# A change to a kernel

A Trainium2 kernel in raw Bass. Each change is traced through the code before it is run; then its result is given, and at the end why.

## The inputs

From the reference program:

~~~python
D_MODEL = 1024
BATCH = 1
SEQ = 128
DEPTH = 1
DEC_BATCH = 1
DEC_SEQ = 1024
PAST_LEN = 256
GRID_W = 64
A_HEADS = 4
A_HEAD_DIM = 64
A_WIDTH = A_HEADS * A_HEAD_DIM
CHUNK = 128
POOL_WINDOWS = (2, 4, 8, 16)
POOL_GROUP = 64
B_WIDTH = len(POOL_WINDOWS) * POOL_GROUP
C_HEADS = 8
QK_NOPE = 64
QK_ROPE = 32
V_DIM = 64
Q_LORA = 384
KV_LORA = 256
C_WIDTH = C_HEADS * V_DIM
MIX_WIDTH = A_WIDTH + B_WIDTH + C_WIDTH
ROPE_AXIS = QK_ROPE // 2
ROPE_THETA = 10000.0
Q_BLOCK = 128
ATTN_SCALE = (QK_NOPE + QK_ROPE) ** -0.5
OFF_U = 0
OFF_V = OFF_U + A_WIDTH
OFF_P = OFF_V + A_WIDTH
OFF_CQ = OFF_P + B_WIDTH
OFF_CKV = OFF_CQ + Q_LORA
OFF_KR = OFF_CKV + KV_LORA
PROJ_COLS = OFF_KR + QK_ROPE
N_EXPERTS = 16
EXPERT_FF = 1024
EC_CAPACITY = 2
NORM_EPS = 1e-6
kernel_name = "hybrid_diffusion_ec_mla_step"
_drawn_inputs = setup_inputs
def setup_inputs(seed: int = 0) -> dict:
    key = jax.random.key(seed)
    ks = jax.random.split(key, 26)
    f32 = jnp.float32
    def nrm(k, shape, scale):
        return jax.random.normal(k, shape, f32) * scale
    return {
        "x_prompt": nrm(ks[0], (BATCH, SEQ, D_MODEL), 1.0),
        "x_sample": nrm(ks[1], (DEC_BATCH, DEC_SEQ, D_MODEL), 1.0),
        "cache_ckv": nrm(ks[2], (DEC_BATCH, DEPTH, PAST_LEN, KV_LORA), 1.0),
        "cache_krope": nrm(ks[3], (DEC_BATCH, DEPTH, PAST_LEN, QK_ROPE), 1.0),
        "c": nrm(ks[4], (DEC_BATCH, D_MODEL), 1.0),
        "c_ctx": nrm(ks[5], (D_MODEL,), 1.0),
        "w_ada": nrm(ks[6], (DEPTH, D_MODEL, 6 * D_MODEL), 0.5 * D_MODEL ** -0.5),
        "b_ada": nrm(ks[7], (DEPTH, 6 * D_MODEL), 0.01),
        "norm1_g": 1.0 + nrm(ks[8], (DEPTH, D_MODEL), 0.05),
        "norm2_g": 1.0 + nrm(ks[9], (DEPTH, D_MODEL), 0.05),
        "w_in": nrm(ks[10], (DEPTH, D_MODEL, PROJ_COLS), D_MODEL ** -0.5),
        "w_s": nrm(ks[11], (DEPTH, A_HEADS, CHUNK, CHUNK), CHUNK ** -0.5),
        "b_s": 1.0 + nrm(ks[12], (DEPTH, A_HEADS, CHUNK), 0.1),
        "w_pool": nrm(ks[13], (DEPTH, len(POOL_WINDOWS), POOL_GROUP, POOL_GROUP), POOL_GROUP ** -0.5),
        "pool_scale": 1.0 + nrm(ks[14], (DEPTH, B_WIDTH), 0.1),
        "q_norm_g": 1.0 + nrm(ks[15], (DEPTH, Q_LORA), 0.05),
        "w_qb": nrm(ks[16], (DEPTH, Q_LORA, C_HEADS * (QK_NOPE + QK_ROPE)), Q_LORA ** -0.5),
        "kv_norm_g": 1.0 + nrm(ks[17], (DEPTH, KV_LORA), 0.05),
        "w_kvb": nrm(ks[18], (DEPTH, KV_LORA, C_HEADS * (QK_NOPE + V_DIM)), KV_LORA ** -0.5),
        "w_out": nrm(ks[19], (DEPTH, MIX_WIDTH, D_MODEL), MIX_WIDTH ** -0.5),
        "w_router": nrm(ks[20], (DEPTH, D_MODEL, N_EXPERTS), D_MODEL ** -0.5),
        "w_e1": nrm(ks[21], (DEPTH, N_EXPERTS, D_MODEL, EXPERT_FF), D_MODEL ** -0.5),
        "w_e3": nrm(ks[22], (DEPTH, N_EXPERTS, D_MODEL, EXPERT_FF), D_MODEL ** -0.5),
        "w_e2": nrm(ks[23], (DEPTH, N_EXPERTS, EXPERT_FF, D_MODEL), EXPERT_FF ** -0.5),
        "final_norm_g": 1.0 + nrm(ks[24], (D_MODEL,), 0.05),
    }
def setup_inputs(seed=0):
    import zlib
    import numpy as np
    out = dict(_drawn_inputs(seed))
    spreads = {}
    factors = {'cache_ckv': 8.0,
     'cache_krope': 8.0,
     'b_ada': 4.416,
     'norm2_g': 5.258,
     'b_s': 4.629,
     'pool_scale': 4.017,
     'q_norm_g': 8.0}
    for name, (base, spread) in spreads.items():
        noise = np.random.default_rng([zlib.crc32(name.encode()), seed]).standard_normal(out[name].shape)
        drawn = base * np.exp(spread * noise) if base else spread * noise
        out[name] = __import__('jax').numpy.asarray(drawn.astype(out[name].dtype))
    for name, factor in factors.items():
        out[name] = (out[name] * factor).astype(out[name].dtype)
    return out
~~~

## The kernel

This version passes the check below. Parts that the changes do not touch are left out, as marked.

~~~python
from contextlib import ExitStack
import numpy as np
import concourse.bass as bass
from concourse import mybir
ALU = mybir.AluOpType
ACT = mybir.ActivationFunctionType
F32 = mybir.dt.float32
U32 = mybir.dt.uint32
AX_X = mybir.AxisListType.X
P = 128
D = 1024
KD = D // P
NS, NPR = 1024, 128
T = NS + NPR
NT = T // P
# ... lines 16 to 20 left out
HEADS, NOPE, ROPE, VD = 8, 64, 32, 64
# ... lines 22 to 25 left out
NE, FF = 16, 1024
# ... lines 27 to 30 left out
EPS = 1e-6
# ... lines 32 to 36 left out
PICKED = T + 1124
V_N1, V_N2, V_C, V_PS, V_QN, V_KN, V_ROWS = 0, 8, 16, 32, 34, 37, 39
def tables():
    eye_ones = np.concatenate([np.eye(P), np.ones((P, P))], 1).astype(np.float32)
    inv = np.zeros((P, 2, FLAT), np.float32)
    for g, w in enumerate((2, 4, 8, 16)):
# ... lines 43 to 47 left out
    axis = ROPE // 2
    freq = (1.0 / (10000.0 ** (np.arange(0, axis, 2, dtype=np.float32) / axis))).astype(np.float32)
# ... lines 50 to 53 left out
    for r in range(ROPE):
        ang = pos[r // axis] * freq[r % 8]
        cos[r, :NS] = np.cos(ang)
        sin[r, :NS] = np.sin(ang) * (-1.0 if r % axis < 8 else 1.0)
# ... lines 58 to 66 left out
def plan_jobs():
    jobs = [("vecs", "D"), ("w_s", "D")]
    jobs += [("h", g, k, "DA"[k % 2]) for g in range(3) for k in range(KD)]
    jobs += [("ada", 0, "D"), ("mod", 0, "D")]
    jobs += [("va", t, "A") for t in range(NT)]
    jobs += [("u", 0, g, "A") for g in range(3)]
    jobs += [("ada", 1, "D"), ("u", 1, 0, "A"), ("mod", 1, "D")] + [("g1", c, hf, "D") for c in range(2) for hf in range(2)]
    jobs += [("u", 1, g, "A") for g in (1, 2)]
    pin = [("pin", m, g, "D") for m in range(2) for g in range(3)]
    jobs += [("ada", 2, "D"), pin[0], ("mod", 2, "D")] + pin[1:]
    latent = [("ckv", m, g, "D") for g in range(3) for m in range(2)]
    latent += [("cq", m, g, "D") for g in range(3) for m in range(3)] + [("kr", 0, "D")]
    gates = [("gate", m, g, "D") for m in range(2) for g in range(3)]
    for n, job in enumerate(latent):
        jobs.append(job)
        if n and latent[n - 1][:2] in (("ckv", 1), ("cq", 2)):
            jobs.append(("sskv" if latent[n - 1][0] == "ckv" else "ssq", latent[n - 1][2], "D"))
        if job[0] == "cq" and gates:
            jobs.append(gates.pop(0))
    jobs += [("kr", g, "D") for g in (1, 2)]
    jobs += [("pool", m, g, "A") for m in range(2) for g in range(3)]
    jobs += [("cache_c", "D"), ("cache_r", "D"), ("new", "D")]
    return jobs
def build(nc, x_prompt, x_sample, cache_ckv, cache_krope, c, c_ctx, w_ada, b_ada, norm1_g, norm2_g,
          w_in, w_s, b_s, w_pool, pool_scale, q_norm_g, w_qb, kv_norm_g, w_kvb, w_out, w_router,
          w_e1, w_e3, w_e2, final_norm_g, eye_ones, inv_count, q_rope, k_rope, flip_count,
          y_prompt, y_sample, new_ckv, new_krope):
    JOBS = plan_jobs()
    NUM = {j[:-1]: n for n, j in enumerate(JOBS)}
    OUT = [sum(j[-1] == JOBS[n][-1] for j in JOBS[:n + 1]) for n in range(len(JOBS))]
    ctx = ExitStack()
    with ctx:
        def sb(name, shape, dt=F32):
            return ctx.enter_context(nc.sbuf_tensor(name, shape, dt))
        def sem(name):
            return ctx.enter_context(nc.semaphore(name))
        ps = ctx.enter_context(nc.psum_tensor("ps", [P, 8, 512], F32))
        bank = [ps[:, b, :] for b in range(8)]
        wreg = sb("wreg", [P, 24576])
# ... lines 106 to 108 left out
        def view(region, at, *dims):
            n = int(np.prod(dims))
            v = region[:, at:at + n]
            if len(dims) == 2:
                return v.rearrange("p (a b) -> p a b", a=dims[0])
            if len(dims) == 3:
                return v.rearrange("p (a b c) -> p a b c", a=dims[0], b=dims[1])
            return v
        w_in_sb = view(wreg, 0, KD, COLS)
        ada_ring = [view(wreg, 11520 + s * 2048, 2048) for s in range(RING)]
        pin = view(wreg, 11520, 2, FLAT)
        win_sum = [view(wreg, 13888 + s * FLAT, FLAT) for s in range(4)]
        cqT = view(wreg, 18624, 3, T)
        q_mul = view(wreg, 22080, T)
        kr_mul = view(wreg, 23232, T)
        qT = view(wreg, 0, 2, T)
        kT = view(wreg, 2304, 2, ALLK)
        v_sb = view(wreg, 5120, 11, P)
        new_out = view(wreg, 6528, KVL + NOPE)
        cache_c = view(wreg, 6848, 2, KVL)
        cache_r = view(wreg, 7360, 2, P)
        w_out_sb = view(wreg, 8192, KD, D)
        x_again = [view(wreg, 16384 + s * D, D) for s in range(2)]
        x2 = [view(wreg, 18432 + s * D, D) for s in range(2)]
        x2n = [view(wreg, 20480 + s * D, D) for s in range(2)]
# ... lines 134 to 140 stand in the diff
        wq_raw = view(hreg, 7680, 3, 2 * QK)
        wq = view(hreg, 8256, 3, 2, P)
        h2T = hT
        y_rows = [view(hreg, s * D, D) for s in range(2)]
        x2_p = view(hreg, 2048, D)
        pick_p = view(hreg, 3072, PSLOTS)
        pick_gate = view(hreg, 3328, PSLOTS)
        pick_gate_T = view(hreg, 3584, 2, P)
        diag_idx = view(hreg, 3840, PSLOTS)
        final_row = view(hreg, 4096, D)
        ypT = view(hreg, YPT, KD, PSLOTS)
        y_p = [view(hreg, 7168 + s * D, D) for s in range(2)]
        diag_gate = view(hreg, 7168, PSLOTS)
        x_sb = view(mreg, 0, NT, D)
# ... lines 155 to 158 left out
        x_rows = [view(mreg, s * D, D) for s in range(2)]
# ... lines 160 to 164 left out
        fin_squares = [view(mreg, s * D, D) for s in range(2)]
# ... lines 166 to 177 left out
        picked = view(creg, PICKED, NE)
# ... lines 179 to 188 left out
        g1_rows = sb("g1_rows", [P, 2, D])
# ... lines 190 to 201 left out
        pick_s = sb("pick_s", [P, NE], U32)
        idx_g = [sb(f"idx_g{s}", [P, 1], U32) for s in range(2)]
        idx_s = sb("idx_s", [P, 1], U32)
        ss_x, rs_x, rx = stat[:, 0:9], stat[:, 9:18], stat[:, 18:27]
        a_max, a_neg, a_sum, a_rec = (stat[:, 28 + 4 * s:32 + 4 * s] for s in range(4))
        ss2, rs2 = stat[:, 44:46], stat[:, 46:48]
        x2_dram = nc.dram_tensor("x2_rows", [NS, D], F32, kind="Internal").ap()
        xn_dram = nc.dram_tensor("xn_rows", [NS, D], F32, kind="Internal").ap()
        def tok_rows(sample, prompt, t):
            return sample[0, t * P:(t + 1) * P, :] if t < NT - 1 else prompt[0]
# ... lines 212 to 244 left out
            "flip_in", "list_ok", "flip_mm", "turned_ok", "merged", "picks_mm", "picks_ok", "r_step"))
        diag_ok, row_mm, onehot_ok, xp_mm, xp_ok, turn_mm, pgt_ok, x2p_in = (sem(s) for s in (
            "diag_ok", "row_mm", "onehot_ok", "xp_mm", "xp_ok", "turn_mm", "pgt_ok", "x2p_in"))
        xp_put, yp_mm, yp_out, prompt_mm, prompt_ok = (sem(s) for s in (
            "xp_put", "yp_mm", "yp_out", "prompt_mm", "prompt_ok"))
        w1_in = [sem(f"w1_in{s}") for s in range(2)]
        w3_in = [sem(f"w3_in{s}") for s in range(2)]
        w2_in = [sem(f"w2_in{s}") for s in range(2)]
        idx_ok, sidx_ok = sem("idx_ok"), sem("sidx_ok")
        rows_in = [sem(f"rows_in{s}") for s in range(2)]
        h_mm, silu_ok, hid_ok, y_mm, y_out, tr_mm, tr_out = (sem(s) for s in (
# ... lines 256 to 265 stand in the diff
            if JOBS[n][0] == "ada":
                eng.wait_ge(ada_mm, (JOBS[n][1] + 1) * KD)
            else:
                eng.wait_ge(job_mm, sum(j[0] != "ada" for j in JOBS[:n + 1]))
        block = ctx.enter_context(nc.Block())
        @block.sync
        def _(sp):
            sp.dma_start(const[:], eye_ones).then_inc(const_in, 16)
            for row, src, n in ((V_N1, norm1_g[0], 8), (V_N2, norm2_g[0], 8), (V_C, c[0], 8), (V_C + 8, c_ctx, 8),
                                (V_PS, pool_scale[0], 2), (V_QN, q_norm_g[0], 3), (V_KN, kv_norm_g[0], 2)):
                sp.dma_start(vecs[row:row + n, :], src.rearrange("(n p) -> n p", p=P)).then_inc(vecs_in, 16)
            sp.dma_start(ws_raw, w_s[0].rearrange("h p q -> p h q")).then_inc(ws_in, 16)
            for t in range(NT):
                sp.dma_start(x_sb[:, t, :], tok_rows(x_sample, x_prompt, t)).then_inc(x_in[t], 16)
# ... lines 280 to 293 left out
            for s, (a, z) in enumerate(((OFF_V, OFF_P), (0, OFF_V), (OFF_P, COLS))):
# ... lines 295 to 331 left out
            for t in range(2):
                sp.dma_start(x_again[t], tok_rows(x_sample, x_prompt, t)).then_inc(xa_in[t], 16)
# ... lines 334 to 347 left out
            for t in range(NT):
                s = t % 2
                sp.wait_ge(x2_ok, t + 1)
                if t < NT - 1:
                    sp.dma_start(x2_dram[t * P:(t + 1) * P, :], x2[s]).then_inc(x2_st[s], 16)
                if t + 2 < NT:
                    sp.dma_start(x_again[s], tok_rows(x_sample, x_prompt, t + 2)).then_inc(xa_in[s], 16)
# ... lines 355 to 362 left out
            sp.dma_start(x2_p, x2[0]).then_inc(x2p_in, 16)
            sp.dma_start(final_row, final_norm_g.rearrange("(a d) -> a d", a=1).to_broadcast([P, D])).then_inc(frow_in, 16)
# ... lines 365 to 370 left out
                sp.dma_start(w2[s], w_e2[0, 0, s * 512:(s + 1) * 512, :].rearrange(
                    "(k p) f -> p k f", p=P)).then_inc(w2_in[s], 16)
            with sp.Fori(0, NE - 1) as e:
                for s in range(2):
                    sp.wait_ge(h_mm, e * 16 + 8 * s + 8)
                    sp.dma_start(w1[s], w_e1[0, bass.ds(e + 1, 1), :, s * 512:(s + 1) * 512].rearrange(
                        "e (k p) f -> p (e k) f", p=P)).then_inc(w1_in[s], 16)
                    sp.dma_start(w3[s], w_e3[0, bass.ds(e + 1, 1), :, s * 512:(s + 1) * 512].rearrange(
                        "e (k p) f -> p (e k) f", p=P)).then_inc(w3_in[s], 16)
                sp.wait_ge(y_mm, e * 8 + 8)
# ... lines 381 to 393 stand in the diff
                g0, gn = GROUPS[g]
                for k in range(KD):
                    mm = pe.matmul(bank[n % 8][:, 0:gn], w_in_sb[:, k, w_at + m * P:w_at + (m + 1) * P],
                                   hT[:, k, g0:g0 + gn], start=(k == 0), stop=(k == KD - 1))
                return mm
            def ada_part(r, ks):
                o = bank[NUM[("ada", r)] % 8]
                pe.wait_ge(cond_ok, 1)
                for k in ks:
                    ch = r * KD + k
# ... lines 404 to 409 left out
            for n, job in enumerate(JOBS):
# ... lines 411 to 422 left out
                elif kind == "w_s":
# ... lines 424 to 426 left out
                elif kind == "ada":
                    ada_part(job[1], range(4 if job[1] else 0, KD))
                elif kind == "mod":
# ... lines 430 to 432 left out
                elif kind == "g1":
# ... lines 434 to 437 left out
                elif kind == "h":
# ... lines 439 to 441 left out
                    for a, t in enumerate(GTILES[g]):
                        mm = pe.transpose(o[:, a * P:(a + 1) * P], x_sb[:, t, k * P:(k + 1) * P], ident)
                elif kind == "va":
# ... lines 445 to 453 left out
                elif kind == "u":
                    pe.wait_ge(w_in_in[1], 16)
                    mm = project(n, 0, job[1], job[2])
                elif kind == "pin":
                    pe.wait_ge(w_in_in[2], 16)
                    mm = project(n, OFF_P, job[1], job[2])
                elif kind == "ckv":
                    mm = project(n, OFF_CKV, job[1], job[2])
                elif kind == "cq":
                    mm = project(n, OFF_CQ, job[1], job[2])
                elif kind in ("sskv", "ssq"):
# ... lines 465 to 474 left out
                elif kind == "kr":
# ... lines 476 to 482 left out
                elif kind == "gate":
# ... lines 484 to 487 left out
                    for a, t in enumerate(GTILES[g]):
# ... lines 489 to 492 left out
                elif kind == "pool":
# ... lines 494 to 499 left out
                elif kind == "cache_c":
# ... lines 501 to 505 left out
                elif kind == "cache_r":
                    for s in range(2):
                        mm = pe.transpose(o[:, s * P:(s + 1) * P], cache_r[:, s, :], ident)
                elif kind == "new":
# ... lines 510 to 516 left out
            last = len(JOBS) - 1
            for n in range(last - 7, last + 1):
# ... lines 519 to 556 left out
            def keys_values(i):
                pe.wait_ge(wkv_in, i * 64 + 64)
                for g, (k0, kn) in enumerate(K_GROUPS):
# ... lines 560 to 570 left out
            def attend(i, fill):
# ... lines 572 to 580 left out
                def weigh(t, half):
                    if t < NT - 1:
                        pe.wait_ge(t_out, i * 50 + turns_before(2 * t + 1, 1 + half) + 1)
                        tiles = range(5 * half, 5 * half + 5)
# ... lines 585 to 587 left out
                    if t > 0 and half == 0:
# ... lines 589 to 623 left out
            def out_proj(x, ks=range(KD)):
                t, hf = divmod(x, 2)
                if ks[0] == 0:
# ... lines 627 to 633 left out
                    elif x >= 4:
                        pe.wait_ge(o_out, x - 3)
                    elif x >= 2:
# ... lines 637 to 645 left out
            with pe.Fori(0, 3) as i:
# ... lines 647 to 674 left out
            def by_expert(g):
# ... lines 676 to 678 left out
                for a, t in enumerate(R_TILES[g]):
                    mm = pe.transpose(bank[(0, 0, 3)[g]][0:NE, a * P:(a + 1) * P], prob_e[:, t, :], ident)
                mm.then_inc(back_mm, 1)
            for t in range(2, 8):
# ... lines 683 to 691 left out
                elif t == 5:
# ... lines 693 to 715 left out
            for a, x in enumerate((diag_idx, diag_gate)):
# ... lines 717 to 726 left out
            for half in range(2):
                mm = pe.transpose(bank[5][:, half * P:(half + 1) * P], pick_gate[:, half * P:(half + 1) * P], ident)
# ... lines 729 to 731 left out
            for a, x in enumerate((list_val, list_idx_f)):
# ... lines 733 to 743 left out
            def gathered(half, b, k, q, first=False):
                if k == 0:
                    pe.wait_ge(rows_in[b], half * 16 + 16)
                if not (first and k < 2):
                    pe.wait_ge(tr_out, q - 1)
                o = bank[6 + k % 2]
                pe.transpose(o[:, 0:CAPS], x_rows[b][:, k * P:(k + 1) * P], ident).then_inc(tr_mm, 1)
            def back(e, k, q):
                if k == 0:
                    pe.wait_ge(y_out, e * 8 + 8)
                pe.wait_ge(tr_out, q - 1)
                o = bank[6 + k % 2]
                pe.transpose(o[:, 0:P], yT[:, k, :], ident).then_inc(tr_mm, 1)
            def expert(half, b, first=False, final=False):
                e = half * 2 + b
                pe.wait_ge(xp_put, e + 1)
                for f in range(8):
                    s = f // 4
                    if f % 4 == 0:
                        pe.wait_ge(w1_in[s], e * 16 + 16)
                        pe.wait_ge(w3_in[s], e * 16 + 16)
                    for w, o, freed in ((w1, bank[f % 2], silu_ok), (w3, bank[2 + f % 2], hid_ok)):
                        if not (first and f < 2):
                            pe.wait_ge(freed, e * 8 + f - 1)
                        for k in range(KD):
                            if f == 0 and w is w1 and k in (0, KD - 1):
                                pe.wait_ge(tr_out, e * 16 + (8 if first else 0) - (k == 0))
# ... lines 771 to 778 stand in the diff
                    if not (first and dm < 2):
                        pe.wait_ge(y_out, e * 8 + dm - 1)
                    for f in range(8):
                        if dm == 0 and f % 4 == 0:
                            pe.wait_ge(w2_in[f // 4], e * 16 + 16)
                        if dm == 0 and f in (0, 7):
                            pe.wait_ge(hid_ok, e * 8 + 7 + f // 7)
                        mm = pe.matmul(bank[4 + dm % 2][:, 0:CAP], w2[f // 4][:, f % 4, dm * P:(dm + 1) * P],
                                       hidT[:, f, :], start=(f == 0), stop=(f == 7))
                    mm.then_inc(y_mm, 1)
# ... lines 789 to 791 left out
            for k in range(KD):
                gathered(0, 0, k, k, first=True)
            expert(0, 0, first=True)
            with pe.Fori(0, NE // 2 - 1) as i2:
                expert(i2, 1)
                expert(i2 + 1, 0)
            expert(NE // 2 - 1, 1, final=True)
            for k in range(KD):
                back(NE - 1, k, NE * 16 - 8 + k)
            for half in range(2):
                for k in range(KD):
                    mm = pe.transpose(bank[2 * half + k // 4][:, k % 4 * P:(k % 4 + 1) * P],
                                      ypT[:, k, half * P:(half + 1) * P], ident)
                mm.then_inc(yp_mm, 1)
            for half in range(2):
                pe.wait_ge(yp_out, half + 1)
                for hf in range(2):
                    mm = pe.matmul(bank[4 + hf], pick_gate_T[:, half, :], y_p[half][:, hf * 512:(hf + 1) * 512],
                                   start=(half == 0), stop=(half == 1))
            mm.then_inc(prompt_mm, 1)
        @block.scalar
        def _(act):
# ... lines 814 to 818 left out
            for t in range(NT):
                act.wait_ge(x_in[t], 16)
                a = act.activation(hreg[:, t * D:(t + 1) * D], x_sb[:, t, :], ACT.Square, accum_out=ss_x[:, t:t + 1])
# ... lines 822 to 824 left out
            act.activation(rs_x, rs_x, ACT.Sqrt).then_inc(sqrt_ok, 1)
            squares = 0
            for n, job in enumerate(JOBS):
                kind = job[0]
                o = bank[n % 8]
                if kind in ("ckv", "cq"):
# ... lines 831 to 840 left out
                    act.activation(sq[:, squares % 4, 0:gn], src[:, job[1], at:at + gn], ACT.Square).then_inc(sq_ok, 1)
                    squares += 1
                if kind in ("sskv", "ssq"):
# ... lines 844 to 846 left out
                    act.activation(rt[:, m % 2, 0:gn], rt[:, m % 2, 0:gn], ACT.Sqrt).then_inc(nsqrt_ok, 1)
# ... lines 848 to 855 left out
                elif kind == "va":
                    if job[1] == 0:
                        act.wait_ge(gain_ok, 1)
                        evicted(act, NUM[("h", 2, KD - 1)])
                        for g, (x, w) in enumerate(GROUPS):
# ... lines 861 to 866 left out
                elif kind == "u":
                    g0, gn = GROUPS[job[2]]
                    a = act.activation(mixT[:, job[1], g0:g0 + gn], o[:, 0:gn], ACT.Gelu_apprx_tanh)
                elif kind == "pool":
# ... lines 871 to 874 left out
            def keys_out(i):
                for g, (k0, kn) in enumerate(K_GROUPS):
# ... lines 877 to 880 left out
            def attend(i):
# ... lines 882 to 887 left out
                for n in range(18):
# ... lines 889 to 897 left out
                    src = ps[:, s:s + 3, :].rearrange("p b f -> p (b f)")[:, 0:w]
                    act.activation(prob[n % 2][:, 0:w], src, ACT.Exp, bias=a_neg[:, n % 4:n % 4 + 1], scale=SCALE,
                                   accum_out=a_sum[:, n % 4:n % 4 + 1]).then_inc(exp_ok, 1)
# ... lines 901 to 905 left out
            with act.Fori(0, 3) as i:
# ... lines 907 to 924 left out
            for t in range(NT):
# ... lines 926 to 936 left out
                act.activation(x2n[s], x2[s], ACT.Square, accum_out=ss2[:, s:s + 1]).then_inc(ss2_ok, 1)
                act.wait_ge(var2_ok, t + 1)
                act.activation(rs2[:, s:s + 1], ss2[:, s:s + 1], ACT.Sqrt).then_inc(sqrt2_ok, 1)
                act.wait_ge(rec2_ok, t + 1)
                act.activation(x2n[s], x2[s], ACT.Copy, scale=rs2[:, s:s + 1]).then_inc(x2n_ok, 1)
            h2_evict(8)
            router_exp(2)
            for k in range(KD):
                act.wait_ge(xp_mm, k // 2 + 1)
                ins = act.activation(xpT[:, k, :], bank[XP_BANK[k // 2]][:, k % 2 * PSLOTS:(k % 2 + 1) * PSLOTS],
                                     ACT.Identity, bias=modT[:, 1, 24 + k:25 + k], scale=gain2[:, 1, k:k + 1])
# ... lines 948 to 954 stand in the diff
                        act.wait_ge(hid_ok, e * 8 + f - 1)
                    act.activation(silu_h[:, f % 2, :], bank[f % 2][:, 0:CAP], ACT.Silu).then_inc(silu_ok, 1)
                for dm in range(8):
                    act.wait_ge(y_mm, e * 8 + dm + 1)
                    act.activation(yT[:, dm, :], bank[4 + dm % 2][:, 0:CAPS], ACT.Copy,
                                   scale=modT[:, 0, 40 + dm:41 + dm])
# ... lines 961 to 986 stand in the diff
            def then(ins):
                steps[0] += 1
                ins.then_inc(dve_step, 1)
                dve.wait_ge(dve_step, steps[0])
            dve.memset(cond[:], 0.0)
            dve.memset(w_pool_sb[:], 0.0)
            dve.memset(b_rows, 0.0).then_inc(cleared, 1)
            def fold_wq(i):
                dve.wait_ge(wq_in, i * 16 + 16)
                for k in range(3):
                    g = vT[:, V_QN + k:V_QN + k + 1]
                    raw = wq_raw[:, k, :].rearrange("p (j f) -> p j f", j=2)
                    dve.tensor_scalar(wq[:, k, :, 0:QK], raw, g, None, ALU.mult)
                    src = raw[:, :, NOPE:QK].rearrange("p j (b s e) -> p j b s e", b=2, s=2)
                    dst = wq[:, k, :, QK:P].rearrange("p j (b s e) -> p j b s e", b=2, s=2)
                    for s in range(2):
                        ins = dve.tensor_scalar(dst[:, :, :, s, :], src[:, :, :, 1 - s, :], g, None, ALU.mult)
                ins.then_inc(wq_ok, 1)
            normed = 0
            for n, job in enumerate(JOBS):
                kind = job[0]
                o = bank[n % 8]
                if job[-1] != "D":
# ... lines 1010 to 1015 left out
                elif kind == "w_s":
                    dve.tensor_copy(wsT[:].rearrange("p h q -> p (h q)"), o).then_inc(out_d, 1)
                    dve.wait_ge(ssx_ok, 3)
                    dve.tensor_scalar(rs_x, ss_x, 1.0 / D, EPS, ALU.mult, ALU.add).then_inc(var_ok, 1)
                    dve.wait_ge(sqrt_ok, 1)
                    dve.reciprocal(rx, rs_x).then_inc(rx_ok, 1)
                    dve.wait_ge(rx_ok, 1)
                    for t in range(NT):
                        dve.tensor_scalar(x_sb[:, t, :], x_sb[:, t, :], rx[:, t:t + 1], None,
                                          ALU.mult).then_inc(xn_ok, 1)
                elif kind == "ada":
# ... lines 1027 to 1029 left out
                    dve.tensor_tensor(mod_rows, o, b_rows[:, r, :], ALU.add).then_inc(out_d, 1)
                elif kind == "mod":
# ... lines 1032 to 1037 left out
                    if r in (0, 2):
                        evicted(dve, n)
                        gain, at, vn = (gain1, 8, V_N1) if r == 0 else (gain2, 32, V_N2)
                        for cnd in range(2):
                            ins = dve.scalar_tensor_tensor(out=gain[:, cnd, :], in0=modT[:, cnd, at:at + 8], scalar=1.0,
                                                           in1=vT[:, vn:vn + 8], op0=ALU.add, op1=ALU.mult)
                        ins.then_inc(gain_ok, 1)
                    if r == 0:
                        dve.wait_ge(gain_ok, 1)
                        evicted(dve, NUM[("h", 2, KD - 2)])
                        for g, (x, w) in enumerate(GROUPS):
                            for k in range(0, KD, 2):
                                ins = dve.tensor_scalar(hT[:, k, x:x + w], hT[:, k, x:x + w],
                                                        gain1[:, g // 2, k:k + 1], modT[:, g // 2, k:k + 1],
                                                        ALU.mult, ALU.add)
                            ins.then_inc(mod_h_d, 1)
                elif kind == "g1":
                    dve.tensor_copy(g1_rows[:, job[1], job[2] * 512:job[2] * 512 + 512], o).then_inc(out_d, 1)
                elif kind == "h":
# ... lines 1057 to 1059 left out
                elif kind == "pin":
# ... lines 1061 to 1071 left out
                elif kind == "ckv":
# ... lines 1073 to 1075 left out
                elif kind == "cq":
                    g0, gn = GROUPS[job[2]]
                    dve.tensor_copy(cqT[:, job[1], g0:g0 + gn], o[:, 0:gn]).then_inc(out_d, 1)
                elif kind in ("sskv", "ssq"):
# ... lines 1080 to 1082 left out
                    evicted(dve, max(x for x in range(n) if JOBS[x][-1] == "D"))
                    r = rt[:, normed % 2, 0:gn]
                    dve.tensor_scalar(r, o[:, 0:gn], 1.0 / width, EPS, ALU.mult, ALU.add).then_inc(nvar_ok, 1)
                    dve.wait_ge(nvar_ok, normed + 1)
                    dve.wait_ge(nsqrt_ok, normed + 1)
                    then(dve.reciprocal(r, r))
                    normed += 1
                    if kind == "sskv":
                        at = g0 if g < 2 else KEYS
                        for m in range(2):
                            ins = dve.scalar_tensor_tensor(out=ckvT[:, m, at:at + gn], in0=ckvT[:, m, at:at + gn],
                                                           scalar=vT[:, V_KN + m:V_KN + m + 1], in1=r,
                                                           op0=ALU.mult, op1=ALU.mult)
                        ins.then_inc(out_d, 1)
                    else:
                        dve.wait_ge(rope_in, 32)
                        dve.tensor_tensor(q_mul[:, g0:g0 + gn], q_mul[:, g0:g0 + gn], r, ALU.mult).then_inc(out_d, 1)
                elif kind == "kr":
# ... lines 1101 to 1107 left out
                    dve.tensor_tensor(tmp, o[0:64, 0:gn], kr_mul[0:64, g0:g0 + gn], ALU.mult)
                    then(dve.tensor_tensor(main, o[64:128, 0:gn], kr_mul[64:128, g0:g0 + gn], ALU.mult))
                    dve.tensor_tensor(kT[64:128, 0, at:at + gn], tmp, main, ALU.add)
                    dve.tensor_tensor(kT[64:128, 1, at:at + gn], tmp, main, ALU.add).then_inc(out_d, 1)
                elif kind == "gate":
# ... lines 1113 to 1117 left out
                    evicted(dve, max(x for x in range(n) if JOBS[x][-1] == "D"))
                    a = gn // P
                    tmp = share[:, 0:gn]
                    then(dve.tensor_tensor(tmp.rearrange("p (a q) -> p a q", a=a),
                                           o[:, 0:gn].rearrange("p (a q) -> p a q", a=a),
                                           bs_sb[:, m:m + 1, :].to_broadcast([P, a, P]), ALU.add))
                    dve.tensor_tensor(mixT[:, m, g0:g0 + gn], mixT[:, m, g0:g0 + gn], tmp, ALU.mult).then_inc(out_d, 1)
                elif kind == "cache_c":
                    dve.tensor_copy(ckvT[:, :, NS:KEYS], o.rearrange("p (k s) -> p k s", k=2)).then_inc(out_d, 1)
                elif kind == "cache_r":
                    dve.tensor_copy(kT[64:128, 0, NS:KEYS], o[64:128, 0:PAST])
                    dve.tensor_copy(kT[64:128, 1, NS:KEYS], o[64:128, 0:PAST]).then_inc(out_d, 1)
                elif kind == "new":
                    dve.tensor_copy(new_out, o[:, 0:KVL + NOPE]).then_inc(out_d, 1)
            evicted(dve, max(n for n in range(len(JOBS)) if JOBS[n][-1] == "D"))
            def queries_out(i, x):
# ... lines 1134 to 1136 left out
                dve.tensor_tensor(qT[:, j, g0:g0 + gn], bank[Q_BANK[x]][:, 0:gn], q_mul[:, g0:g0 + gn],
                                  ALU.mult).then_inc(q_out, 1)
# ... lines 1139 to 1143 left out
            def highest(i, n):
# ... lines 1145 to 1147 left out
                src = ps[:, s:s + 3, :].rearrange("p b f -> p (b f)")[:, 0:w]
# ... lines 1149 to 1151 left out
                dve.tensor_scalar(a_neg[:, r:r + 1], a_max[:, r:r + 1], -SCALE, None, ALU.mult).then_inc(neg_ok, 1)
# ... lines 1153 to 1157 left out
            def attend(i, more):
                def weighed(t):
                    dve.wait_ge(pv_mm, i * NT + t + 1)
                    dve.tensor_copy(mreg[:, bass.ds(i * T + 4 * T + t * P, P)], bank[7][:, 0:P]).then_inc(pv_out, 1)
                for n in range(18):
# ... lines 1163 to 1169 left out
                    dve.reciprocal(a_rec[:, r:r + 1], a_sum[:, r:r + 1]).then_inc(rec_ok, 1)
                    dve.wait_ge(rec_ok, i * 18 + n + 1)
                    dve.tensor_scalar(prob[n % 2][:, 0:w], prob[n % 2][:, 0:w], a_rec[:, r:r + 1], None,
                                      ALU.mult).then_inc(norm_ok, 1)
# ... lines 1174 to 1183 left out
            with dve.Fori(0, 3) as i:
# ... lines 1185 to 1187 left out
            def o_evict(x):
# ... lines 1189 to 1194 left out
                dve.tensor_tensor(x2[s][:, hf * 512:(hf + 1) * 512], bank[o_bank(x)],
                                  g1_rows[:, t // 8, hf * 512:(hf + 1) * 512], ALU.mult).then_inc(o_out, 1)
            def norm2(t):
                s = t % 2
                dve.wait_ge(ss2_ok, t + 1)
                dve.tensor_scalar(ss2[:, s:s + 1], ss2[:, s:s + 1], 1.0 / D, EPS, ALU.mult, ALU.add).then_inc(var2_ok, 1)
                dve.wait_ge(sqrt2_ok, t + 1)
                dve.reciprocal(rs2[:, s:s + 1], rs2[:, s:s + 1]).then_inc(rec2_ok, 1)
# ... lines 1203 to 1218 left out
            def normalised(g):
                a, z = R_TILES[g][0], R_TILES[g][-1] + 1
                dve.wait_ge(r_exp, g + 1)
                routed(dve.tensor_reduce(r_stat[:, 1, a:z], prob_e[:, a:z, :], AX_X, ALU.add))
                routed(dve.reciprocal(r_stat[:, 2, a:z], r_stat[:, 1, a:z]))
                dve.tensor_tensor(prob_e[:, a:z, :], prob_e[:, a:z, :],
                                  r_stat[:, 2, a:z].unsqueeze(2).to_broadcast([P, z - a, NE]),
                                  ALU.mult).then_inc(prob_ok, 1)
# ... lines 1227 to 1244 left out
            def prompt_diagonals():
                routed(dve.tensor_copy(top_idx_f[0:NE, CAPS:CAP], list_idx[:, 2 * CAPS:CAPS + CAP]))
                for out, src in ((diag_idx, top_idx_f), (diag_gate, top_val)):
                    ins = dve.tensor_tensor(out[0:NE, :].rearrange("p (e s) -> p e s", e=NE),
                                            src[0:NE, CAPS:CAP].unsqueeze(1).to_broadcast([NE, NE, CAPP]),
                                            ident[0:NE, 0:NE].unsqueeze(2).to_broadcast([NE, NE, CAPP]), ALU.mult)
                ins.then_inc(diag_ok, 1)
            def prompt_picks():
                dve.wait_ge(row_mm, 1)
                routed(dve.tensor_scalar(pick_p, bank[5][:, 0:PSLOTS], flip_sb[:, P:P + 1], None, ALU.is_equal))
                dve.tensor_tensor(pick_gate, pick_p, bank[5][:, PSLOTS:2 * PSLOTS], ALU.mult).then_inc(onehot_ok, 1)
# ... lines 1256 to 1317 left out
            routed(dve.tensor_scalar(last_i, last_i, float(R_TILES[1][0] * P), None, ALU.add))
# ... lines 1319 to 1321 left out
            mask, diff = merge_mask[0:NE, :], merge_diff[0:NE, :]
            dve.tensor_tensor(mask, first_v, last_v, ALU.is_ge)
            dve.tensor_tensor(top_val[0:NE, 0:CAPS], first_v, last_v, ALU.max)
            routed(dve.tensor_tensor(diff, first_i, last_i, ALU.subtract))
            routed(dve.tensor_tensor(diff, diff, mask, ALU.mult))
            dve.tensor_tensor(top_idx_f[0:NE, 0:CAPS], diff, last_i, ALU.add).then_inc(merged, 1)
            dve.wait_ge(picks_mm, 1)
            dve.tensor_copy(picked, bank[4][:, 0:NE])
            dve.tensor_copy(pick_s[:], bank[4][:, NE:2 * NE]).then_inc(picks_ok, 1)
            def gathered(b, k, q):
# ... lines 1332 to 1342 stand in the diff
                for f in range(8):
                    dve.wait_ge(silu_ok, e * 8 + f + 1)
# ... lines 1345 to 1352 stand in the diff
            for k in range(KD):
                gathered(0, k, k)
            expert(0, 0, first=True)
            expert(1, 1, unscattered=True)
            expert(2, 0, unscattered=True)
            with dve.Fori(1, NE // 2 - 1) as i2:
# ... lines 1359 to 1383 stand in the diff
            def then(ins):
                steps[0] += 1
                ins.then_inc(pool_step, 1)
                pool.wait_ge(pool_step, steps[0])
            pool.wait_ge(ada_mm, 24)
            pool.memset(pin, 0.0).then_inc(pool_cleared, 1)
            pool.wait_ge(inv_in, 16)
            for m in range(2):
                evicted(pool, NUM[("pin", m, 2)])
                p, a, b = pin[:, m, :], win_sum[2 * m], win_sum[2 * m + 1]
                then(pool.memset(b[:, 0:FLAT], 0.0))
                then(pool.memset(a[:, 0:FLAT], 0.0))
                then(pool.tensor_tensor(a[:, 1:FLAT], p[:, 1:FLAT], p[:, 0:FLAT - 1], ALU.add))
                lo = 64 if m == 0 else 0
                then(pool.tensor_tensor(b[lo:, 2:FLAT - 1], a[lo:, 1:FLAT - 2], a[lo:, 3:FLAT], ALU.add))
                if m == 1:
                    then(pool.tensor_tensor(a[:, 4:FLAT - 4], b[:, 2:FLAT - 6], b[:, 6:FLAT - 2], ALU.add))
                    then(pool.tensor_tensor(b[64:, 8:FLAT - 8], a[64:, 4:FLAT - 12], a[64:, 12:FLAT - 4], ALU.add))
                then(pool.tensor_tensor(a[0:64, :], a[0:64, :], inv_sb[0:64, m, :], ALU.mult))
                then(pool.tensor_tensor(a[64:, :], b[64:, :], inv_sb[64:, m, :], ALU.mult))
# ... lines 1404 to 1406 left out
            for t in range(NT):
                pool.wait_ge(o_out, 2 * t + 2)
                pool.wait_ge(xa_in[t % 2], 16 * (t // 2 + 1))
                pool.tensor_tensor(x2[t % 2], x2[t % 2], x_again[t % 2], ALU.add).then_inc(x2_ok, 1)
            def gather(e, b, later=True):
                if later:
                    pool.wait_ge(h_mm, (e - 2) * 16 + 1)
                pool.tensor_copy(idx_g[b][:], pick_s[:, e:e + 1]).then_inc(idx_ok, 1)
                pool.wait_ge(idx_ok, e + 1)
                pool.indirect_dma_start(out=x_rows[b], out_offset=None, in_=xn_dram,
                                        in_offset=bass.IndirectOffsetOnAxis(ap=idx_g[b][:], axis=0)
# ... lines 1418 to 1420 left out
            def scatter(e, b, ready):
                pool.tensor_copy(idx_s[:], pick_s[:, e:e + 1]).then_inc(sidx_ok, 1)
                pool.wait_ge(sidx_ok, e + 1)
                pool.wait_ge(tr_out, ready)
                pool.indirect_dma_start(out=x2_dram, out_offset=bass.IndirectOffsetOnAxis(ap=idx_s[:], axis=0),
                                        in_=y_rows[b], in_offset=None, compute_op=ALU.add).then_inc(added, 16)
                if e + 2 < NE:
                    put_prompt(e + 2)
                pool.wait_ge(added, (e + 1) * 16)
            pool.wait_ge(picks_ok, 1)
            for s in range(2):
                pool.wait_ge(xn_st[s], 16 * 4)
                pool.wait_ge(x2_st[s], 16 * 4)
            gather(0, 0, later=False)
            gather(1, 1, later=False)
# ... lines 1436 to 1445 stand in the diff
CHUNK_TILES = (4, 4, 2)
def o_bank(x):
    return (1, 2, 0, 3)[x] if x < 4 else 1 + x % 2
# ... lines 1449 to 1455 stand in the diff
        'w_e1', 'w_e3', 'w_e2', 'final_norm_g']
_OUTS = [(1, NPR, D), (1, NS, D), (1, 1, NPR, KVL), (1, 1, NPR, ROPE)]
def kernel(**inputs):
    import concourse.bacc as _bacc
    from concourse.bass_utils import run_bass_kernel_spmd as _run
    nc = _bacc.Bacc("TRN2", target_bir_lowering=False, num_devices=1)
    arrays, args = {}, []
    for name, a in [(n, inputs[n]) for n in _INS] + list(tables().items()):
        a = np.ascontiguousarray(a)
        arrays[f"in_{name}_dram"] = a
        args.append(nc.dram_tensor(f"in_{name}_dram", a.shape, mybir.dt.from_np(a.dtype), kind="ExternalInput").ap())
    for i, shape in enumerate(_OUTS):
# ... lines 1468 to 1470 left out
    return tuple(r.results[0][f"out_{i}_dram"] for i in range(len(_OUTS)))
~~~

## The check

Each version is built for the chip and then run in the instruction-level simulator with its race detector on. The run must end, and the outputs must be finite and agree with the reference within bounds. A version can fail by a data race, a semaphore race, a deadlock, NaN or inf, wrong values, a read of memory that it has not written, or a refusal by the build. The simulator fills memory that was never written with NaN and refuses most reads of bytes that still belong to an earlier tile.

## Change 1, to the kernel above

~~~diff
--- before.py
+++ after.py
@@ -134,7 +134,8 @@
         w1 = [view(wreg, s * 4096, KD, 512) for s in range(2)]
         w3 = [view(wreg, 8192 + s * 4096, KD, 512) for s in range(2)]
         w2 = [view(wreg, 16384 + s * 4096, 4, D) for s in range(2)]
-        x_fin = [view(wreg, t * D, D) for t in range(NT)]
+        x_fin = [view(wreg, (0, 8192)[t // 4] + t % 4 * D, D) for t in range(8)]
+        p_fin = view(wreg, 12288, D)
         hT = view(hreg, 0, KD, T)
         prob = [view(hreg, s * KEYS, KEYS) for s in range(2)]
         probT = view(hreg, 2 * KEYS, 4, KEYS)
@@ -256,10 +257,13 @@
             "h_mm", "silu_ok", "hid_ok", "y_mm", "y_out", "tr_mm", "tr_out"))
         added = sem("added")
         fin_in = [sem(f"fin_in{t}") for t in range(NT - 1)]
-        fin_st = sem("fin_st")
-        frow_in = sem("frow_in")
+        fin_st, frow_in, late_in, late_ok, late_st, p_st = (sem(s) for s in (
+            "fin_st", "frow_in", "late_in", "late_ok", "late_st", "p_st"))
         fss_ok, fvar_ok, fsqrt_ok, frec_ok, fin_ok = (sem(s) for s in (
             "fss_ok", "fvar_ok", "fsqrt_ok", "frec_ok", "fin_ok"))
+        fin_sets = [(x_fin[t], ss_x[:, t:t + 1], rs_x[:, t:t + 1]) for t in range(8)]
+        fin_sets += [(y_rows[1], ss2[:, 0:1], rs2[:, 0:1]), (p_fin, ss2[:, 1:2], rs2[:, 1:2])]
+        LATE, PROMPT = 8, 9
         def evicted(eng, n):
             eng.wait_ge(out_d if JOBS[n][-1] == "D" else out_a, OUT[n])
         def computed(eng, n):
@@ -381,13 +385,18 @@
                 for s in range(2):
                     sp.dma_start(w2[s], w_e2[0, bass.ds(e + 1, 1), s * 512:(s + 1) * 512, :].rearrange(
                         "e (k p) f -> p (e k) f", p=P)).then_inc(w2_in[s], 16)
-            sp.wait_ge(added, 16 * NE)
+            sp.wait_ge(h_mm, 16 * (NE - 1) + 8)
+            sp.wait_ge(added, 16 * (NE - 1))
             for t in range(NT - 1):
                 sp.dma_start(x_fin[t], x2_dram[t * P:(t + 1) * P, :]).then_inc(fin_in[t], 16)
-            for n, t in enumerate(FIN_ORDER):
-                sp.wait_ge(fin_ok, n + 1)
-                sp.dma_start(tok_rows(y_sample, y_prompt, t), x_fin[t]).then_inc(fin_st, 16)
-            sp.wait_ge(fin_st, 16 * NT)
+            for t in range(NT - 1):
+                sp.wait_ge(fin_ok, t + 1)
+                sp.dma_start(y_sample[0, t * P:(t + 1) * P, :], x_fin[t]).then_inc(fin_st, 16)
+            sp.wait_ge(fin_ok, PROMPT + 1)
+            sp.dma_start(y_prompt[0], p_fin).then_inc(p_st, 16)
+            sp.wait_ge(fin_st, 16 * (NT - 1))
+            sp.wait_ge(p_st, 16)
+            sp.wait_ge(late_st, 16)
         @block.tensor
         def _(pe):
             def project(n, w_at, m, g):
@@ -771,8 +780,8 @@
                             mm = pe.matmul(o[:, 0:CAP], w[s][:, k, (f % 4) * P:(f % 4 + 1) * P], xsT[b][:, k, :],
                                            start=(k == 0), stop=(k == KD - 1))
                         mm.then_inc(h_mm, 1)
-                    if not first:
-                        back(e - 1, f, e * 16 + f)
+                    for k in (() if first else (2 * f, 2 * f + 1) if final and f < 4 else () if final else (f,)):
+                        back(e - 1, k, e * 16 + k)
                 for dm in range(8):
                     if not final:
                         gathered(half + b, 1 - b, dm, e * 16 + 8 + dm)
@@ -948,7 +957,22 @@
             ins.then_inc(xp_ok, 1)
             act.wait_ge(turn_mm, 1)
             act.activation(pick_gate_T, bank[5][:, 0:2 * P].rearrange("p (h t) -> p h t", h=2), ACT.Copy).then_inc(pgt_ok, 1)
-            def expert(e, first=False):
+            def fin_square(n):
+                rows, ss, _ = fin_sets[n]
+                if n < LATE:
+                    act.wait_ge(fin_in[n], 16)
+                elif n == LATE:
+                    act.wait_ge(late_ok, KD)
+                else:
+                    act.wait_ge(prompt_ok, 1)
+                if n >= 2:
+                    act.wait_ge(fss_ok, n - 1)
+                act.activation(fin_squares[n % 2], rows, ACT.Square, accum_out=ss).then_inc(fss_ok, 1)
+            def fin_sqrt(n):
+                rs = fin_sets[n][2]
+                act.wait_ge(fvar_ok, n + 1)
+                act.activation(rs, rs, ACT.Sqrt).then_inc(fsqrt_ok, 1)
+            def expert(e, first=False, final=False):
                 for f in range(8):
                     act.wait_ge(h_mm, e * 16 + 2 * f + 1)
                     if not (first and f < 2):
@@ -961,26 +985,24 @@
                     act.activation(hreg[:, bass.ds(e * CAPP + YPT + dm * PSLOTS, CAPP)],
                                    bank[4 + dm % 2][:, CAPS:CAP], ACT.Copy,
                                    scale=modT[:, 1, 40 + dm:41 + dm]).then_inc(y_out, 1)
+                    if final:
+                        fin_square(dm)
+                        if dm > 0:
+                            fin_sqrt(dm - 1)
             expert(0, first=True)
-            with act.Fori(1, NE) as e:
+            with act.Fori(1, NE - 1) as e:
                 expert(e)
+            expert(NE - 1, final=True)
+            fin_sqrt(7)
             for half in range(2):
                 act.wait_ge(yp_mm, half + 1)
                 act.activation(y_p[half], ps[:, 2 * half:2 * half + 2, :].rearrange("p b f -> p (b f)"),
                                ACT.Copy).then_inc(yp_out, 1)
-            for n in range(NT + 1):
-                if n < NT:
-                    t = FIN_ORDER[n]
-                    if t == NT - 1:
-                        act.wait_ge(prompt_ok, 1)
-                    else:
-                        act.wait_ge(fin_in[t], 16)
-                    if n >= 2:
-                        act.wait_ge(fss_ok, n - 1)
-                    act.activation(fin_squares[n % 2], x_fin[t], ACT.Square, accum_out=ss_x[:, n:n + 1]).then_inc(fss_ok, 1)
-                if n > 0:
-                    act.wait_ge(fvar_ok, n)
-                    act.activation(rs_x[:, n - 1:n], rs_x[:, n - 1:n], ACT.Sqrt).then_inc(fsqrt_ok, 1)
+                if half == 0:
+                    fin_square(LATE)
+            fin_sqrt(LATE)
+            fin_square(PROMPT)
+            fin_sqrt(PROMPT)
         @block.vector
         def _(dve):
             steps = [0]
@@ -1332,11 +1354,18 @@
                 dve.wait_ge(tr_mm, q + 1)
                 dve.tensor_scalar(xsT[b][:, k, 0:CAPS], bank[6 + k % 2][:, 0:CAPS], gain2[:, 0, k:k + 1],
                                   modT[:, 0, 24 + k:25 + k], ALU.mult, ALU.add).then_inc(tr_out, 1)
-            def back(e, b, k, q, first=False):
+            def back(e, b, k, q, first=False, last=False):
                 if k == 0 and not first:
                     dve.wait_ge(added, (e - 1) * 16)
                 dve.wait_ge(tr_mm, q + 1)
                 o = bank[6 + k % 2]
+                if last:
+                    if k == 0:
+                        dve.wait_ge(late_in, 16)
+                    dve.scalar_tensor_tensor(out=y_rows[b][:, k * P:(k + 1) * P], in0=o[:, 0:P],
+                                             scalar=picked[:, e:e + 1], in1=y_rows[1 - b][:, k * P:(k + 1) * P],
+                                             op0=ALU.mult, op1=ALU.add).then_inc(late_ok, 1)
+                    return
                 dve.tensor_scalar(y_rows[b][:, k * P:(k + 1) * P], o[:, 0:P],
                                   creg[:, bass.ds(PICKED + e, 1)], None, ALU.mult).then_inc(tr_out, 1)
             def expert(e, b, first=False, unscattered=False, final=False):
@@ -1345,8 +1374,8 @@
                     dve.wait_ge(h_mm, e * 16 + 2 * f + 2)
                     dve.tensor_tensor(hidT[:, f, :], bank[2 + f % 2][:, 0:CAP], silu_h[:, f % 2, :],
                                       ALU.mult).then_inc(hid_ok, 1)
-                    if not first:
-                        back(e - 1, 1 - b, f, e * 16 + f, first=unscattered)
+                    for k in (() if first else (2 * f, 2 * f + 1) if final and f < 4 else () if final else (f,)):
+                        back(e - 1, 1 - b, k, e * 16 + k, first=unscattered)
                 for dm in range(8):
                     if not final:
                         gathered(1 - b, dm, e * 16 + 8 + dm)
@@ -1359,25 +1388,34 @@
                 expert(i2 * 2 + 1, 1)
                 expert(i2 * 2 + 2, 0)
             expert(NE - 1, 1, final=True)
+            def fin_var(n):
+                _, ss, rs = fin_sets[n]
+                dve.wait_ge(fss_ok, n + 1)
+                dve.tensor_scalar(rs, ss, 1.0 / D, EPS, ALU.mult, ALU.add).then_inc(fvar_ok, 1)
+            def fin_scale(n):
+                rows, ss, rs = fin_sets[n]
+                dve.wait_ge(fsqrt_ok, n + 1)
+                dve.reciprocal(ss, rs).then_inc(frec_ok, 1)
+                dve.wait_ge(frec_ok, n + 1)
+                dve.scalar_tensor_tensor(out=rows, in0=rows, scalar=ss, in1=final_row,
+                                         op0=ALU.mult, op1=ALU.mult).then_inc(fin_ok, 1)
+            def fin_norm(n):
+                fin_var(n)
+                fin_scale(n)
+            dve.wait_ge(frow_in, 16)
+            for t in range(NT - 1):
+                fin_var(t)
+                if t > 0:
+                    fin_scale(t - 1)
+            fin_scale(7)
             for k in range(KD):
-                back(NE - 1, 1, k, NE * 16 - 8 + k)
-            dve.wait_ge(frow_in, 16)
+                back(NE - 1, 1, k, NE * 16 - 8 + k, last=True)
+            fin_norm(LATE)
             dve.wait_ge(prompt_mm, 1)
             dve.wait_ge(x2p_in, 16)
-            dve.tensor_tensor(x_fin[NT - 1], x2_p, ps[:, 4:6, :].rearrange("p b f -> p (b f)"),
+            dve.tensor_tensor(p_fin, x2_p, ps[:, 4:6, :].rearrange("p b f -> p (b f)"),
                               ALU.add).then_inc(prompt_ok, 1)
-            for n in range(NT + 1):
-                if n < NT:
-                    dve.wait_ge(fss_ok, n + 1)
-                    dve.tensor_scalar(rs_x[:, n:n + 1], ss_x[:, n:n + 1], 1.0 / D, EPS, ALU.mult,
-                                      ALU.add).then_inc(fvar_ok, 1)
-                if n > 0:
-                    t = FIN_ORDER[n - 1]
-                    dve.wait_ge(fsqrt_ok, n)
-                    dve.reciprocal(rx[:, n - 1:n], rs_x[:, n - 1:n]).then_inc(frec_ok, 1)
-                    dve.wait_ge(frec_ok, n)
-                    dve.scalar_tensor_tensor(out=x_fin[t], in0=x_fin[t], scalar=rx[:, n - 1:n], in1=final_row,
-                                             op0=ALU.mult, op1=ALU.mult).then_inc(fin_ok, 1)
+            fin_norm(PROMPT)
         @block.gpsimd
         def _(pool):
             steps = [0]
@@ -1436,10 +1474,18 @@
             pool.wait_ge(xp_ok, 1)
             put_prompt(0)
             put_prompt(1)
-            for e in range(NE):
+            for e in range(NE - 1):
                 if e + 2 < NE:
                     gather(e + 2, e % 2)
-                scatter(e, e % 2, min(e * 16 + 24, NE * 16))
+                scatter(e, e % 2, e * 16 + 24)
+            pool.tensor_copy(idx_s[:], pick_s[:, NE - 1:NE]).then_inc(sidx_ok, 1)
+            pool.wait_ge(sidx_ok, NE)
+            pool.indirect_dma_start(out=y_rows[0], out_offset=None, in_=x2_dram,
+                                    in_offset=bass.IndirectOffsetOnAxis(ap=idx_s[:], axis=0)).then_inc(late_in, 16)
+            pool.wait_ge(fin_st, 16 * (NT - 1))
+            pool.wait_ge(fin_ok, LATE + 1)
+            pool.indirect_dma_start(out=y_sample[0], out_offset=bass.IndirectOffsetOnAxis(ap=idx_s[:], axis=0),
+                                    in_=y_rows[1], in_offset=None).then_inc(late_st, 16)
 Q_BANK = (1, 2, 4, 5, 0, 3)
 K_GROUPS = ((0, 512), (512, 512), (1024, 384))
 V_BANK, V_TILES = (5, 3, 4), (4, 4, 3)
@@ -1449,7 +1495,6 @@
 def turns_before(n, ch):
     return 3 * n + ch if n < 16 else 32 + n
 XP_BANK = (1, 2, 6, 7)
-FIN_ORDER = (NT - 1,) + tuple(range(NT - 1))
 LAST_SQ = {2 * g + 1: ("sskv", g) for g in range(3)} | {6 + 3 * g + 2: ("ssq", g) for g in range(3)}
 _INS = ['x_prompt', 'x_sample', 'cache_ckv', 'cache_krope', 'c', 'c_ctx', 'w_ada', 'b_ada', 'norm1_g', 'norm2_g',
         'w_in', 'w_s', 'b_s', 'w_pool', 'pool_scale', 'q_norm_g', 'w_qb', 'kv_norm_g', 'w_kvb', 'w_out', 'w_router',
~~~

### Trace

1. Hunks in order.
 - `x_fin` becomes eight tiles at wreg words 0-4095 and 8192-12287. `p_fin` sits at 12288-13311.
 - New semaphores are `late_in`, `late_ok`, `late_st` and `p_st`. `fin_sets` pairs rows with statistics columns, using `y_rows[1]` for LATE and `p_fin` for PROMPT.
 - SP loads x_fin after `h_mm` 248 and `added` 240, stores eight tiles, then stores the prompt.
 - PE: the final expert does its backs two per f, for f<4.
 - ACT: `fin_square`/`fin_sqrt`, interleaved with the last expert's dm loop. The Fori shrinks to (1, NE-1).
 - DVE: `back` gains `last`, which multiplies and adds into `y_rows[1]` and increments `late_ok`. The final backs are doubled as on PE. The final norm is rewritten.
 - Pool: the scatter runs for experts 0-14. Expert 15 gets a gather into `y_rows[0]` and an indirect store into `y_sample`. `FIN_ORDER` goes.

2. wreg overlap. w1[0] is words 0-4095, w3[0] is 8192-12287 and w3[1] is 12288-16383. Each f increments `h_mm` twice, so `sp.wait_ge(h_mm, 16 * (NE - 1) + 8)` = 248 means f=0..3 of expert 15 have finished. Those are exactly the uses of slot s=0, so x_fin lands on dead weights. `p_fin` (in w3[1]) is written by DVE only after `dve.wait_ge(prompt_mm, 1)`, which PE raises after every expert matmul. Matmuls complete in program order, as the Trainium skill's TensorE page states. No overlap remains.

3. Are the x2_dram reads at 240 too early? Pool's `pool.wait_ge(added, (e + 1) * 16)` runs per scatter, so 240 means that scatters 0-14 have landed in full. Expert 15 is no longer scattered into x2_dram. The load is ordered.

4. PE backs of expert 14 inside final expert 15: q = 240+k.
 - f=0 does k=0,1 and waits `tr_out` 239 and 240.
 - f=1 does k=2,3 and waits 241 and 242.
 - f=3 does k=6,7 and waits 245 and 246.
 DVE mirrors it: after hid f it runs back 2f and 2f+1, waiting `tr_mm` 241 and 242 at f=0. PE's k=2 needs back 0 evicted, and DVE does that as soon as `tr_mm` is 241. After these backs `tr_out` stands at 248, and Pool's `scatter(14)` waits 14*16+24 = 248. The pair loop has no cycle.

5. ACT in expert 15. `fin_square(dm)` waits `fin_in[dm]`, and SP's loads need `added` 240, so they need scatter 14 and hence DVE's eight backs in f<4. DVE needs only silu and `h_mm` there, and ACT has issued all eight Silu before its dm loop. `y_out` is incremented before `fin_square`, so PE's dm matmuls advance. `fin_sqrt(dm-1)` waits `fvar_ok` dm. DVE raises it in `fin_var` after expert(15), and that needs only `fss_ok`. DVE runs fin_var(0), fin_var(1), fin_scale(0); ACT runs square 0, square 1, sqrt 0. Each wait is met by an earlier instruction on the other side.

6. `fin_squares` shares mreg 0-2047 with `x_rows`. The last transposes of x_rows[1] (for expert 15) lie in expert 14's dm loop, ahead of the `y_mm` that ACT waits on. The reuse is safe.

7. Statistics. Each n has its own ss and rs column. `dve.reciprocal(ss, rs)` is followed by `dve.wait_ge(frec_ok, n + 1)` before ss is used as a scalar. That covers the same-engine read after write for which the Trainium skill's VectorE page asks a semaphore.

8. The tail: PE's last loop is printed and unchanged, `for k in range(KD): back(NE - 1, k, NE * 16 - 8 + k)`, so q = 248+k. PE's `back` holds `pe.wait_ge(tr_out, q - 1)`. Who now raises `tr_out` for these eight? On DVE, `back(..., last=True)` ends with `.then_inc(late_ok, 1)` and `return`, before the line that has `.then_inc(tr_out, 1)`.

9. Counting every `tr_out` increment: the prologue `gathered(0, k, k)` gives 8, `gathered` in experts 0-14 gives 15*8 = 120, and backs of experts 0-14 give 15*8 = 120. The total is 248. The old total was 256, which agrees with the removed `min(e*16+24, NE*16)`. The printed ACT expert code raises only silu_ok and y_out, and the old cap of 256 leaves no room for another source.

10. Running PE's last loop:
 - k=0: needs `y_out` 128 (ACT raises it in its dm loop) and `tr_out` 247; goes, `tr_mm` 249.
 - k=1: needs 248; goes, `tr_mm` 250.
 - k=2: needs 249; the count stays at 248 for ever.
 
11. DVE: after `late_in` 16 (Pool's gather needs only `added` 240), k=0 and k=1 run on `tr_mm` 249 and 250 and bring `late_ok` to 2. k=2 waits `tr_mm` 251, which PE would raise only past its own wait. ACT cannot free it: PE's yp transposes come after the stuck loop, so ACT sits at `yp_mm` 1. SP stores eight tiles and then waits `fin_ok` 10. Pool passes `fin_st` 128 and waits `fin_ok` 9, which DVE never reaches. Every queue is stopped.

12. Remaining places. `y_rows[0]` is regathered after scatter 14 completed (`added` 240). `y_rows[1]` is overwritten after `late_in`, whose DMA was issued behind that same wait. The y_sample scatter follows all eight plain stores through `fin_st` 128. `in1=y_rows[1 - b]` is SBUF and `in0` is the only PSUM tensor input, so the operands are legal.

13. Weighing. No race, unwritten read or bad operand appears before the tail, on the printed lines. The stall at k=2 is certain on every schedule, because it rests on a count that stops at 248 against a wait for 249. The forecast is a deadlock of PE and DVE over `tr_out` and `tr_mm` in the last expert's back transposes.

Verdict before the run: it deadlocks (chance of passing: 3 in 100).

### Result

The version deadlocked.

~~~text
DeadlockException: Deadlock detected!
simulate(): machine quiescent with 50 timeline(s) still parked — deadlock:
  core 0 I-304: parked on SemWait { wait: SyncWait { sync_type: semaphore, id: 252, ant_name: Some("fin_ok"), wait_mode: sem_ge_imm, wait_value: Some(10), wait_reg: None }, receive_overhead_ns: 0 }
  core 0 I-4013: parked on SemWait { wait: SyncWait { sync_type: semaphore, id: 232, ant_name: Some("tr_out"), wait_mode: sem_ge_imm, wait_value: Some(249), wait_reg: None }, receive_overhead_ns: 29 }
~~~

## Trying a fix

Steps 8 to 11 already found this fault. The message's `tr_out` wait for 249 is PE's k=2 in the last `back` loop, where the count stops at 248; its `fin_ok` wait for 10 is SP's, starved downstream. The repair restores DVE's `tr_out` increments, which PE's printed wait expects.

~~~diff
--- before.py
+++ after.py
@@ -258,6 +258,6 @@
         added = sem("added")
         fin_in = [sem(f"fin_in{t}") for t in range(NT - 1)]
-        fin_st, frow_in, late_in, late_ok, late_st, p_st = (sem(s) for s in (
-            "fin_st", "frow_in", "late_in", "late_ok", "late_st", "p_st"))
+        fin_st, frow_in, late_in, late_st, p_st = (sem(s) for s in (
+            "fin_st", "frow_in", "late_in", "late_st", "p_st"))
         fss_ok, fvar_ok, fsqrt_ok, frec_ok, fin_ok = (sem(s) for s in (
             "fss_ok", "fvar_ok", "fsqrt_ok", "frec_ok", "fin_ok"))
@@ -963,5 +963,5 @@
                     act.wait_ge(fin_in[n], 16)
                 elif n == LATE:
-                    act.wait_ge(late_ok, KD)
+                    act.wait_ge(tr_out, NE * 16)
                 else:
                     act.wait_ge(prompt_ok, 1)
@@ -1365,5 +1365,5 @@
                     dve.scalar_tensor_tensor(out=y_rows[b][:, k * P:(k + 1) * P], in0=o[:, 0:P],
                                              scalar=picked[:, e:e + 1], in1=y_rows[1 - b][:, k * P:(k + 1) * P],
-                                             op0=ALU.mult, op1=ALU.add).then_inc(late_ok, 1)
+                                             op0=ALU.mult, op1=ALU.add).then_inc(tr_out, 1)
                     return
                 dve.tensor_scalar(y_rows[b][:, k * P:(k + 1) * P], o[:, 0:P],
~~~

The eight late backs raise `tr_out` from 248 to 256, so PE's waits up to 254 are met, and ACT's wait for 256 covers all of `y_rows[1]`. Pool's wait for 248 precedes its `late_in` gather, and hence every added increment. The risk is a fault the stall hid: the final norm's buffers, the prompt tail, or the indirect store into `y_sample`. Their printed waits appear complete, so passing is likely. Chance of passing: 85 in 100.

The patched version passed the check.

The run confirms that PE's closing loop drains and that all waits of the tail are met. The patch cures the fault: each of the eight late evictions raises `tr_out` again, and ACT's wait for 256 covers them all. It gives up none of the change's overlaps, since `late_ok` counted only these same eight evictions. The patched version was not run on a chip.

## Why change 1 failed

The rule that decides the case comes from the code: every wait needs enough increments of its own semaphore, and an increment of another one never counts, even if it marks the same event. Before the change every DVE `back` ended in the `tr_out` increment, and with the increments of `gathered` the total was 256. A chip would hang too (not run): the Trainium skill's page on debugging hangs lists an unsatisfiable set of semaphore waits among the usual causes.

The trace in hindsight. The forecast was right, by the right cause. Steps 8 to 10 decided it: the early `return`, the total of 248 and the stall at k=2. Step 11's account of SP is confirmed too.

Step 5's "DVE needs only silu and `h_mm` there" is too narrow: `back` also waits on `tr_mm` 241 to 248 and, at k=0, on `added` 13 × 16 = 208. Its statement that `fin_var` "needs only `fss_ok`" also leaves out `dve.wait_ge(frow_in, 16)`, which stands before the loop. All of these waits are met, so its conclusion stands. Two smaller slips change nothing. In step 9 the ACT code of the last expert also raises `fss_ok` and `fsqrt_ok`, through `fin_square` and `fin_sqrt`, though not `tr_out`. In step 11 Pool's gather also waits on `sidx_ok` 16, which Pool's own copy raises.

The patched version passes with the loads at `added` 240, the doubled backs and the interleaved squares unchanged, so in the simulator the doubts of steps 3 to 6 close. Step 9 leaned on a partly unprinted kernel, but cross-checked against the old cap of 256.

To carry over. When a change gives some calls of a shared helper their own branch with a different semaphore, list every wait on the old semaphore, on all engines, and recount its total against the largest value still awaited.
